# A change to a kernel

A Trainium2 kernel in raw Bass. Each change is traced through the code before it is run; then its result is given, and at the end why.

## The inputs

From the reference program:

~~~python
D_MODEL = 1024
BATCH = 1
SEQ = 512
DEPTH = 1
PLE_DIM = 256
MLA_HEADS = 4
QK_NOPE_DIM = 128
QK_ROPE_DIM = 64
QK_HEAD_DIM = QK_NOPE_DIM + QK_ROPE_DIM
V_HEAD_DIM = 128
Q_LORA_RANK = 256
KV_LORA_RANK = 128
ROPE_THETA = 10000.0
MLA_WIDTH = MLA_HEADS * V_HEAD_DIM
Q_BLOCK = 128
MLSTM_HEADS = 4
MLSTM_HEAD_DIM = 128
MLSTM_WIDTH = MLSTM_HEADS * MLSTM_HEAD_DIM
CONV_WIDTH = 4
CHUNK = 64
D_MIX = MLA_WIDTH + MLSTM_WIDTH
IN_SIZES = (Q_LORA_RANK, KV_LORA_RANK, QK_ROPE_DIM, MLSTM_WIDTH, MLSTM_WIDTH, MLSTM_WIDTH, MLSTM_WIDTH, MLSTM_HEADS, MLSTM_HEADS)
D_IN = sum(IN_SIZES)
D_FF = ((8 * D_MODEL + 3 * 256 - 1) // (3 * 256)) * 256
EPS = 1e-6
DIFF_HEADS = 4
DIFF_HEAD_DIM = 64
DIFF_WIDTH = DIFF_HEADS * 2 * DIFF_HEAD_DIM
FOX_HEADS = 8
FOX_HEAD_DIM = 64
FOX_WIDTH = FOX_HEADS * FOX_HEAD_DIM
MIX_WIDTH = DIFF_WIDTH + FOX_WIDTH
IN_COLS = 3 * DIFF_WIDTH + 3 * FOX_WIDTH + FOX_HEADS
D_FF_2 = 4 * D_MODEL
N_BUCKETS = 32
MAX_DISTANCE = 128
NEG = -1e30
def setup_inputs(seed=0):
    out = dict(first_inputs(seed))
    for name, value in second_inputs(seed + 1).items():
        if name != "x":
            out[name + "_2"] = value
    return out
def setup_inputs(seed=0):
    import zlib
    import numpy as np
    out = dict(_drawn_inputs(seed))
    spreads = {}
    factors = {'q_norm': 4.841,
     'kv_norm': 2.756,
     'conv_b': 14.835,
     'gate_bias_i': 200.0,
     'b_f_2': 48.032,
     'lam_q1_2': 200.0,
     'lam_k1_2': 4.229,
     'lam_q2_2': 120.336,
     'lam_k2_2': 21.592,
     'subln_g_2': 2.743,
     'mlstm_norm': 5.226}
    for name, (base, spread) in spreads.items():
        noise = np.random.default_rng([zlib.crc32(name.encode()), seed]).standard_normal(out[name].shape)
        drawn = base * np.exp(spread * noise) if base else spread * noise
        out[name] = __import__('jax').numpy.asarray(drawn.astype(out[name].dtype))
    for name, factor in factors.items():
        out[name] = (out[name] * factor).astype(out[name].dtype)
    return out
~~~

## The kernel

This version passes the check below. Parts that the changes do not touch are left out, as marked.

~~~python
import math
from contextlib import ExitStack
import numpy as np
import concourse.bass as bass
from concourse import mybir
F32 = mybir.dt.float32
F32R = mybir.dt.float32r
I32 = mybir.dt.int32
ALU = mybir.AluOpType
ACT = mybir.ActivationFunctionType
AXIS_X = mybir.AxisListType.X
P = 128
# ... lines 13 to 15 left out
KD = D // P
EPS = 1e-6
NEG = -1e30
Q_RANK, KV_RANK, ROPE, NOPE, MLA_V, MLA_H = 256, 128, 64, 128, 128, 4
ML_H, ML_D, ML_W, TAPS = 4, 128, 512, 4
FF1 = 2816
KF1 = FF1 // P
PLE = 256
C_KV, C_ROPE = Q_RANK, Q_RANK + KV_RANK
C_MQ = C_ROPE + ROPE
C_MK, C_MV, C_MO, C_MI = (C_MQ + n * ML_W for n in (1, 2, 3, 4))
C_MF = C_MI + ML_H
MLA_SCALE = float(np.float32((NOPE + ROPE) ** -0.5))
ML_SCALE = float(np.float32(ML_D ** -0.5))
# ... lines 30 to 37 left out
BUCKETS, MAX_DISTANCE = 32, 128
BIAS_W = 2 * P
DOWN = 2.0 ** -32
CLAMP = 2.0 ** 58
OVERFLOWS = 2.0 ** 28.5
SMALLEST = 2.0 ** -50
# ... lines 44 to 52 stand in the diff
          ("up_0_rest", HALF2 - 4), ("down_0", 2 * KD), ("up_1", HALF2), ("down_1", 2 * KD)]
GROUP = 4
SLAB0, NSLABS = {}, 0
for _name, _n in PHASES:
    SLAB0[_name] = NSLABS
    NSLABS += _n
SLAB0["glu"], SLAB0["up_0"] = SLAB0["glu_rest"] - GROUP, SLAB0["up_0_rest"] - GROUP
OUT1 = [SLAB0["out1"] + n for n in range(KD)]
# ... lines 61 to 63 left out
def out_slot(slabs, m):
    return slabs[m] % 2
def used_by(slabs, m):
    return slabs[m] + 1
# ... lines 68 to 81 left out
for _n, (_name, _t, _a) in enumerate(NORMS):
# ... lines 83 to 99 left out
H0 = {"attn_post": 0, "attn_post_b": KD, "ffn_post": 2 * KD, "ple": 3 * KD, "post_2": 4 * KD, "post_2_b": 5 * KD, "mlp_post_2": 6 * KD}
U0 = [0, KD, 3 * KD, 4 * KD, 5 * KD]
SPLITS = ([f"mv{t}" for t in range(ST)] + ["kpe0", "kpe1"] + CONV[0:2] + ["cq0", "cq1", "ckv"] + CONV[2:]
          + ["qpe0"] + [f"v{t}" for t in range(ST)] + ["kn0", "qn0", "kn1", "qn1", "qpe1", "kn2", "kn3", "qn2", "qn3"] + ["p0", "p1"]
          + ["dq0", "dk0"] + [f"bias{h}" for h in range(4)] + [f"dv{t}" for t in range(ST)]
          + ["dq1", "dk1", "dq2", "dk2", "dq3", "dk3", "fq0", "fk0", "fq1", "fk1"]
          + ["ncum"] + [f"fv{t}" for t in range(ST)] + ["fq2", "fk2", "fq3", "fk3"])
SPLIT_NO = {name: n for n, name in enumerate(SPLITS)}
# ... lines 108 to 116 left out
            return a, v
        v -= HEADS[a] * ST
def halves(key, *steps):
    return {step: (key, n * KD // 2, (n + 1) * KD // 2) for n, step in enumerate(steps)}
def quarters(key, first):
# ... lines 122 to 128 stand in the diff
                  for key in EXPANDED}
EXPANSION_BLOCK = {"qpe0": 0, "qpe1": 2, "v0": 4, "v1": 4, "v2": 4, "v3": 4, "kn0": 0, "kn1": 1, "kn2": 2, "kn3": 3, "qn0": 4, "qn1": 6,
# ... lines 131 to 146 stand in the diff
    f = FILLS[a].get(step)
    return f[0] if f and f[1] == 0 else None
def fill_ended(a, step):
    f = FILLS[a].get(step)
    return f[0] if f and f[2] == (KD // 2 if f[0][:2] == "oa" else KD) else None
PROJECTED = ["dq0", "dk0", "dq1", "dk1", "dq2", "dk2", "dq3", "dk3", "fq0", "fk0", "fq1", "fk1", "fq2", "fk2", "fq3", "fk3"]
# ... lines 153 to 189 left out
    return slice(j * HALF, (j + 1) * HALF)
def operand_tiles(key):
    h = int(key[2])
    return (df_tiles(h) if key[0] == "d" else FX_TILES[h])[key[1]]
def low_tiles(key):
# ... lines 195 to 201 stand in the diff
def at(n, it, per):
    return it * per + n
def at_head(a, step, lag):
    first = 0
    for other in PASSES[a] if a in PASSES else PASSES["first"]:
# ... lines 207 to 213 left out
def plan_psum(sem):
    uses, freed = {}, {}
    def use(key, bank, full, free, turns=1, step=0):
        uses[key] = (bank, freed.get(bank), full)
        freed[bank] = (free[0], free[1] + (turns - 1) * step)
    def slab(name, n=0):
        return (sem.slab_used, SLAB0[name] + n + 1)
# ... lines 221 to 224 left out
        use(("stat", name), bank_of, (sem.stat_ready, n + 1), (sem.root_done, n + 1))
        use(("spread", name), bank_of, (sem.spread_ready, n + 1), (used, value))
    def fill(key):
        own = SECOND_FILL_BANK if key in SECOND_FILLS else STAT_BANK
        if key[:2] == "oa":
# ... lines 230 to 235 stand in the diff
            n = EXPANDED.index(key)
            filled = slab(EXPANSION_SLAB[key]) if key in LAST_EXPANSION else (sem.expanded, sum(k not in LAST_EXPANSION for k in EXPANDED[:n + 1]))
            use(key, own, filled, (sem.rope_read, 2 + int(key[3])) if key[:3] == "qpe" else split(key))
        elif key == "mlstat":
            use(("stat", "ml"), STAT_BANK, (sem.stat_ready, NORM_NO["ml"] + 1), (sem.ml_mean, 1))
        elif key[:6] == "mlnorm":
            h = int(key[6])
            filled = (sem.spread_ready, NORM_NO["ml"] + 1) if h == ML_H - 1 else (sem.ml_spread, h + 1)
            use(("spread", f"ml{h}"), own, filled, (sem.head_normed, h + 1))
        else:
            use(key, own, slab(key), (sem.projected, PROJECTED.index(key) + 1))
    def attention(g):
        for step in range(units_of(g) + LAG_TAIL[g]):
            if fill_begun(g, step) and fill_begun(g, step) not in SECOND_FILLS:
# ... lines 250 to 264 left out
    def second_fills(g):
        for step in range(units_of(g) + LAG_TAIL[g]):
            if fill_begun(g, step) in SECOND_FILLS:
                fill(fill_begun(g, step))
    for t in range(ST):
        use(f"mv{t}", t, slab("mv", 3), split(f"mv{t}"))
    stat("attn_pre", sem.rstd_copied, 1)
    use("rg", 4, slab("rg"), (sem.rope_read, 1))
    use("lambda", 6, (sem.lambda_ready, 1), (sem.lambda_exp, 1))
    for n, name in enumerate(("cq0", "cq1", "ckv")):
        use(name, (5, 6, 0)[n], slab(name), (sem.rank_copied, n + 1))
    for n, name in enumerate(DENSE):
# ... lines 277 to 279 left out
        taken = (sem.gate_in, int(name[2]) + 1) if name[1] == "o" else (sem.conv_in, CONV.index(name) + 1)
        use(name, (1, 2, 3, 5, 6, 0, 1, 2, 3, 0, 6, 5)[n], slab(name), taken)
# ... lines 282 to 285 left out
    for m in range(KD - 2):
        use(("out1", m, 0), 1 + m % 2, (sem.slab_used, used_by(OUT1, m)), (sem.out_copied, m + 1))
    for m in (KD - 2, KD - 1):
        use(("out1", m, 0), 1 + m % 2, (sem.part_done, m - KD + 3), (sem.out_copied, m + 1))
    for m in (KD - 2, KD - 1):
        use(("out1", m, 1), 4 + m % 2, (sem.slab_used, used_by(OUT1, m)), (sem.out_copied, m + 3))
# ... lines 292 to 300 left out
    for i in range(4):
        use(("glu", i), (5, 6, 2, 3)[i], (sem.slab_used, SLAB0["glu"] + i + 1), glu_free(i), KF1 // 2, 2)
    for i in range(2):
        use(("down1", i), i, (sem.slab_used, SLAB0["down1"] + 3 * i + 3), (sem.out_copied, KD + 2 + i + 1), 4, 2)
    stat("ffn_post", sem.y_scaled, Y0["ffn_post"] + KD)
    for n in range(KD):
        use(f"proj{n}", (2, 3, 4, 5, 6, 0, 1, 2)[n], (sem.slab_used, SLAB0["proj"] + n // 4 + 1), (sem.proj_done, n + 1))
    for m in range(KD):
        use(("ple", m), (3, 4, 5, 6, 0, 1, 3, 4)[m], (sem.slab_used, SLAB0["ple"] + max(GROUP, m + 1)), (sem.ple_sigmoid, m + 1))
    stat("pre_2", sem.rstd_copied, 3)
    for n, name in enumerate(("dq0", "dk0", "dq1")):
        use(name, (5, 6, 4)[n], slab(name), (sem.projected, n + 1))
    for t in range(ST):
        use(f"dv{t}", t, slab("dv", 3), split(f"dv{t}"))
# ... lines 315 to 317 left out
    for t in range(ST):
        use(f"fv{t}", (2, 6, 3, 4)[t], slab("fv", 3), split(f"fv{t}"))
# ... lines 320 to 352 left out
class Semaphores:
    def __init__(self, new):
        self.slab_hi = new("slab_hi")
        self.slab_lo = new("slab_lo")
# ... lines 357 to 394 left out
        self.out_gate = new("out_gate")
        self.gate_in = new("gate_in")
# ... lines 397 to 468 left out
def build(nc, xT, pT_in, pos_in, cols_in, square_in, onehot_in, relb_in, stream, out):
    scratch = nc.dram_tensor("bias_rows", [DF_H, S], F32, kind="Internal").ap()
    decay_rows = nc.dram_tensor("decay_rows", [ML_H, S], F32, kind="Internal").ap()
    with ExitStack() as ctx:
        def sb(name, shape, dt):
            return ctx.enter_context(nc.sbuf_tensor(name, shape, dt))
# ... lines 475 to 511 left out
        sem = Semaphores(lambda name: ctx.enter_context(nc.semaphore(name)))
# ... lines 513 to 521 left out
        def full(eng, key, it=0, step=0):
# ... lines 523 to 579 left out
        def _(sp):
# ... lines 581 to 596 left out
            def twice(h):
                sp.wait_ge(sem.operand_lo, SPLIT_NO[f"dk{h}"] + 1)
                for j in range(2):
                    own, other = head_rows(j), head_rows(1 - j)
                    for tile in (df_tiles(h)["k"][j], df_tiles(h)["low"][j]):
                        sp.dma_start(arena[other, tile].bitcast(F32), arena[own, tile].bitcast(F32)).then_inc(key_twice[h], 16)
            def fox_query(p):
                sp.wait_ge(sem.operand_hi, SPLIT_NO[f"fq{p}"] + 1)
                for j in range(2):
                    own = head_rows(j)
                    sp.dma_start(arena[own, FX_TILES[p]["one"][j]].bitcast(F32), arena[own, FX_TILES[p]["q"][j]].bitcast(F32)).then_inc(fox_query_set[p], 16)
            def fox_key(p):
                sp.wait_ge(sem.operand_hi, SPLIT_NO[f"fk{p}"] + 1)
                for j in range(2):
                    own, other = head_rows(j), head_rows(1 - j)
                    sp.dma_start(arena[other, FX_TILES[p]["k"][j]].bitcast(F32), arena[own, FX_TILES[p]["k"][j]].bitcast(F32)).then_inc(fox_key_set[p], 16)
# ... lines 613 to 659 left out
        def _(pool):
# ... lines 661 to 688 left out
            for h in GATE_TANH.values():
                pool.wait_ge(sem.out_tanh, h - 1)
                nc.gpsimd.tensor_scalar(t(MO + h), t(MO + h), 1.0, 0.5, ALU.add, ALU.mult).then_inc(sem.out_gate, 1)
            pool.wait_ge(sem.hidden_scaled, KF1)
# ... lines 693 to 713 left out
        def _(pe):
# ... lines 715 to 723 left out
            def slab(n, slot, blk, width=P):
                return [w[:, slot, blk * P:blk * P + width] for w in (w_hi, w_lo)]
# ... lines 726 to 1022 left out
            def out1(m, c, part_, between=None):
# ... lines 1024 to 1026 left out
                for k in range(KD // 2 if begun else KD):
# ... lines 1028 to 1030 left out
                    last = three(o[:, part_], slab(0, out_slot(OUT1, m), k), pair(MIX_HI + k, MIX_LO + k, cols_=part_), k == 0 and not begun, k == last_k)
# ... lines 1032 to 1039 left out
            for m in range(KD - 2):
                out1(m, 0, slice(0, S)).then_inc(sem.slab_used, 1)
            for m in (KD - 2, KD - 1):
                out1(m, 0, EARLY).then_inc(sem.part_done, 1)
            out1(KD - 2, 1, LATE, at_place(3, stat, "attn_post")).then_inc(sem.slab_used, 1)
            out1(KD - 1, 1, LATE, at_place(0, spread, "attn_post")).then_inc(sem.slab_used, 1)
# ... lines 1046 to 1053 left out
            def glu(it):
                for i in range(4):
# ... lines 1056 to 1059 left out
                    for k in range(KD):
                        last = three(o[:, :], slab(0, slot, k), u(k), k == 0, k == KD - 1)
# ... lines 1062 to 1068 left out
            with pe.Fori(3, KF1 // 2) as it:
                glu(it)
            def down1(it):
                for i in range(2):
                    o = None
                    for n in range(3):
                        slot = arrived("down1", 3 * i + n, it, 6)
                        if n == 0:
                            key = ("down1", i)
# ... lines 1078 to 1080 left out
                        for k in range(SLAB * n, min(SLAB * n + SLAB, KF1)):
                            if first_turn(it) and i == 0:
                                pe.wait_ge(sem.hidden_lo, k + 1)
                            last = three(o[:, :], slab(0, slot, k % SLAB), pair(k, KF1 + k), k == 0, k == KF1 - 1)
                        last.then_inc(sem.slab_used, 1)
            down1(0)
            with pe.Fori(1, KD // 2) as it:
                down1(it)
            pe.wait_ge(sem.operand_lo, SPLIT_NO["p1"] + 1)
            for n in range(2):
                slot = arrived("proj", n)
                for m in range(4):
                    last = features(f"proj{4 * n + m}", slot, 2 * m, [u(6), u(7)])
# ... lines 1094 to 1098 left out
            group([("ple", m) for m in range(GROUP)], "ple", 2)
            for m in range(GROUP, KD):
                features(("ple", m), arrived("ple", m), 0, [gate_u(k) for k in range(KD)]).then_inc(sem.slab_used, 1)
            def first_projection(key, fresh, places):
                slot, o = arrived(key), claim(key)
                for k in range(KD):
                    if fresh:
                        u_ready(3, k)
                    last = three(o[:, :], slab(0, slot, k), u(k), k == 0, k == KD - 1)
# ... lines 1108 to 1115 left out
            def df_score(n, h, i):
# ... lines 1117 to 1123 left out
                for j in range(2):
                    o = claim(("score", "df", n, j))
                    queries = arena[:, df_tiles(h)["q"][j], i * P:w]
                    pe.matmul(o[:, 0:w], queries, arena[:, df_tiles(h)["k"][j], 0:w], start=True, stop=False)
                    pe.matmul(o[:, 0:w], queries, arena[:, df_tiles(h)["low"][j], 0:w], start=False, stop=False)
# ... lines 1129 to 1138 left out
            for n in range(KD // 2):
                slot = arrived("fv", n)
                for k in (2 * n, 2 * n + 1):
                    for i in range(ST):
                        o = claim(f"fv{i}") if k == 0 else bank[uses[f"fv{i}"][0]]
                        x = [part_[:, k, i * P:(i + 1) * P] for part_ in (u_hi, u_lo)]
                        last = three(o[:, :], x, slab(0, slot, (k % 2) * ST, S), k == 0, k == KD - 1)
# ... lines 1146 to 1150 left out
            def fx_score(n, h, i):
# ... lines 1152 to 1160 left out
                for queries, keys in (("q", "k"), ("one", "low")):
                    pe.matmul(o[:, 0:w], arena[:, FX_TILES[p][queries][j], i * P:w], arena[:, FX_TILES[p][keys][j], 0:w],
                              start=queries == "q", stop=False)
                pe.matmul(o[:, i * P:w], ident_r, mask_r, start=False, stop=True).then_inc(sem.score_ready, 1)
            attention("fx", {"fx": fx_score}, {"fx": lambda h, j: [fx_values(j)[:, h * P + n * FX_D:h * P + (n + 1) * FX_D] for n in range(2)]}, fx_fill)
            def ob(m, c, part_, between=None):
# ... lines 1167 to 1169 left out
                for k in range(KD // 2):
                    if (m, c) == (0, 0):
                        pe.wait_ge(sem.mix_lo, FX_SPLIT[2 * k + 1] + 1)
                    last = three(o[:, part_], slab(0, out_slot(OUT2B, m // 2), m % 2 * (KD // 2) + k), pair(MIX_HI + 4 + k, MIX_LO + 4 + k, cols_=part_), k == 0, k == KD // 2 - 1)
# ... lines 1174 to 1192 left out
            for half in range(2):
                first_loop = 0 if half else GROUP // 2
                peeled = 1 if half else 3 * GROUP // 2
                def up(it, half=half, first_loop=first_loop):
                    for i in range(2):
# ... lines 1198 to 1203 left out
                        for k in range(KD):
                            last = three(o[:, :], slab(0, slot, k), u(k), k == 0, k == KD - 1)
# ... lines 1206 to 1214 left out
                def down(it, tiles_=range(2), half=half):
                    for i in tiles_:
                        o = None
                        for n in range(2):
# ... lines 1219 to 1225 left out
                            for k in range(SLAB * n, SLAB * n + SLAB):
                                if first_turn(it) and i == 0:
                                    pe.wait_ge(sem.hidden_lo, KF1 + half * HALF2 + k + 1)
                                last = three(o[:, :], slab(0, slot, k % SLAB), pair(k, HALF2 + k), k == 0, k == HALF2 - 1)
# ... lines 1230 to 1235 left out
            for c, part_ in enumerate(PARTS):
                o = claim(("last", c))
                for k in range(HALF2):
# ... lines 1239 to 1241 left out
                    last = three(o[:, part_], slab(0, slot, k % SLAB), pair(k, HALF2 + k, cols_=part_), k == 0, k == HALF2 - 1)
# ... lines 1243 to 1257 left out
        def _(act):
            def slab_hi(s, it=0, step=0):
                s += 1
                if isinstance(it, int) and at(s, it, step) >= NSLABS:
                    return
                act.wait_ge(slab_loaded[s % 2], at((s // 2 + 1) * 16, it, step // 2 * 16))
                if s >= 2:
                    act.wait_ge(sem.slab_used, at(s - 1, it, step))
                nc.scalar.activation(w_hi[:, s % 2], raw[:, s % 2], ACT.Copy).then_inc(sem.slab_hi, 1)
            def out_hi(slabs, m):
                slab_hi(slabs[m] - 1)
# ... lines 1269 to 1273 left out
            def stacked_hi(name, pair_, src, scale=1.0):
                for j in range(2):
                    own = head_rows(j)
                    ins = nc.scalar.activation(arena[own, pair_[j]], src[own, :], ACT.Copy, scale=scale)
                ins.then_inc(sem.operand_hi, 1)
            def root(name, width, eps="eps"):
                i = token_tiles(name)
                own = slice(i[0], i[-1] + 1)
                o = full(act, ("stat", name))
                sums = o[:, i[0] * P::P] if name == "mlp_post_2_b" else o[:, own]
                nc.scalar.activation(roots[:, RSTD0[name], own], sums, ACT.Sqrt, scale=1.0 / width, bias=col(eps)).then_inc(sem.root_done, 1)
# ... lines 1285 to 1309 left out
            def pre_hi_by_parts(r, name, norm, gain, between, begun=0):
                for c, part_ in enumerate(PARTS):
# ... lines 1312 to 1401 left out
            slab_hi(SLAB0[DENSE[0]])
            rank_square(2)
            def convolved(n):
                h, keys = n // 2, n % 2
                acc = conv_tile(n)
                act.wait_ge(sem.conv_done, n + 1)
                nc.scalar.activation(acc, acc, ACT.Silu).then_inc(sem.conv_silu, 1)
                act.wait_ge(sem.conv_silu, n + 1)
                operand_hi(CONV[n], ar((KH if keys else QH) + h), acc, ML_SCALE if keys else 1.0)
            def out_gates(*heads):
                for h in heads:
# ... lines 1413 to 1420 stand in the diff
                if name[1] == "o":
                    continue
                if name == "mq2":
                    out_gates(0, 1)
                n = CONV.index(name)
# ... lines 1426 to 1439 left out
                if n == 2:
                    for k, name in enumerate(("cq0", "cq1", "ckv")):
# ... lines 1442 to 1476 left out
            def first_head(step):
                if step in ROTARY_SPLIT:
                    n = ROTARY_SPLIT[step]
                    act.wait_ge(sem.rope_added, 2 + n)
                    stacked_hi(f"qpe{n}", A_QPE[2 * n:2 * n + 2], t(TMP), MLA_SCALE)
                if step in GATE_TANH:
                    h = GATE_TANH[step]
                    act.wait_ge(sem.gate_in, h + 1)
# ... lines 1485 to 1491 left out
            def first_convert(step):
                if step in FIRST_CONVERT:
                    slab_hi(SLAB0[FIRST_CONVERT[step]])
# ... lines 1495 to 1497 left out
            def copy_and_square(name, norm, slabs, it):
                for i in range(2):
                    for n in range(slabs):
                        slab_hi(SLAB0[name] + slabs * i + n, it, 2 * slabs)
                    o = full(act, (name, i), it, 2 * slabs)
# ... lines 1503 to 1508 left out
            def out1(m, c, part_):
                o = full(act, ("out1", m, c))
# ... lines 1511 to 1514 left out
            for m in range(KD - 2):
                out_hi(OUT1, m + 2)
                out1(m, 0, slice(0, S))
                if m + 1 < GROUP:
                    aside_hi(FIRST["glu"][m + 1])
            for m in (KD - 2, KD - 1):
                out1(m, 0, EARLY)
            root("attn_post", D)
            out1(KD - 2, 1, LATE)
            part_hi("attn_post", "ffn_pre_norm", 0, 0)
            out1(KD - 1, 1, LATE)
# ... lines 1526 to 1551 left out
            with act.Fori(3, KF1 // 2) as it:
                glu(it)
            nc.scalar.activation(root_table[:, :], col("one"), ACT.Sqrt)
            copy_and_square("down1", "ffn_post", 3, 0)
# ... lines 1556 to 1558 left out
            with act.Fori(1, KD // 2) as it:
                copy_and_square("down1", "ffn_post", 3, it)
            slab_hi(SLAB0["proj"])
# ... lines 1562 to 1565 left out
            def keep_projection(*tiles_):
                for n in tiles_:
                    act.wait_ge(sem.y_scaled, Y0["ffn_post"] + n + 1)
                    nc.scalar.activation(t(n), full(act, f"proj{n}")[:, :], ACT.Copy).then_inc(sem.proj_done, 1)
            gate_hi(0)
            slab_hi(SLAB0["proj"] + 1)
# ... lines 1572 to 1575 left out
            slab_hi(SLAB0["ple"])
# ... lines 1577 to 1579 left out
            slab_hi(SLAB0["ple"] + 1)
# ... lines 1581 to 1584 left out
            slab_hi(SLAB0["ple"] + 2)
            gate_hi(7)
            slab_hi(SLAB0["ple"] + 3)
            def next_hi(k):
                act.wait_ge(sem.h_done, H0["ple"] + k + 1)
                nc.scalar.activation(u_hi[:, k], h_sb[:, k], ACT.Copy, scale=col("ln_attn_pre_2", k)).then_inc(sem.u_hi, 1)
                nc.scalar.activation(t(k), h_sb[:, k], ACT.Square).then_inc(sem.sq_done, 1)
            def gate(m):
                o = full(act, ("ple", m))
                if m >= 2:
                    act.wait_ge(sem.h_done, H0["ple"] + m - 1)
# ... lines 1596 to 1598 left out
            slab_hi(SLAB0["ple"] + 4)
# ... lines 1600 to 1603 left out
            slab_hi(SLAB0["ple"] + 5)
# ... lines 1605 to 1607 left out
            slab_hi(SLAB0["ple"] + 6)
# ... lines 1609 to 1611 left out
            slab_hi(SLAB0["ple"] + 7)
# ... lines 1613 to 1674 left out
            def fx_head(step):
                h = at_head("fx", step, LAG_HEAD["fx"])
                if h == FX_H - 1:
                    own = fx_split_rows(h)
                    nc.scalar.activation(arena[own, MIX_HI + 4 + h // 2], full(act, ("ctx", "fx", h))[head_rows(0), :], ACT.Copy).then_inc(sem.mix_hi, 1)
# ... lines 1680 to 1683 left out
                if h in FX_SPLIT:
                    own = fx_split_rows(h)
                    act.wait_ge(sem.ctx_summed, h + 1)
                    nc.scalar.activation(arena[own, MIX_HI + 4 + h // 2], tiles[own, MO + h // 2], ACT.Copy).then_inc(sem.mix_hi, 1)
# ... lines 1688 to 1727 left out
            for half in range(2):
                first = KF1 + half * HALF2
# ... lines 1730 to 1762 left out
            for c, (name, part_) in enumerate((("mlp_post_2", EARLY), ("mlp_post_2_b", LATE))):
# ... lines 1764 to 1771 left out
        def _(dve):
# ... lines 1773 to 1785 left out
            def slab_lo(s, it=0, step=0):
                s += 1
                if isinstance(it, int) and at(s, it, step) >= NSLABS:
                    return
                dve.wait_ge(sem.slab_hi, at(s + 1, it, step))
                low(w_lo[:, s % 2], raw[:, s % 2], w_hi[:, s % 2]).then_inc(sem.slab_lo, 1)
            def out_lo(slabs, m):
                slab_lo(slabs[m] - 1)
# ... lines 1794 to 1799 left out
            def stacked_lo(name, hi, lo, src, scale, swap):
                dve.wait_ge(sem.operand_hi, SPLIT_NO[name] + 1)
                for j in range(2):
                    own = head_rows(j)
                    ins = low(arena[head_rows(1 - j) if swap else own, lo[j]], src[own, :], arena[own, hi[j]], scale)
# ... lines 1805 to 1828 left out
            def inverse_root(name):
                n = RSTD0[name]
                dve.wait_ge(sem.root_done, NORM_NO[name] + 1)
                if name not in ("ml", "df"):
                    i = token_tiles(name)
                    own = slice(i[0], i[-1] + 1)
                    nc.vector.reciprocal(rstds[:, n, own], roots[:, n, own]).then_inc(sem.rstd_done, 1)
# ... lines 1836 to 1879 left out
            def post_norm_by_parts(name, gain, r, pre_gain, between):
                for c, part_ in enumerate(PARTS):
                    own = name + "_b" * c
                    factor = rstd(own)
# ... lines 1884 to 1887 left out
                    def scaled(k):
                        if k >= 2:
                            dve.wait_ge(sem.h_done, H0[own] + k - 1)
                        stt(tiles[:, TMP + k % 2, part_], tiles[:, k, part_], col(gain, k), factor[:, part_], ALU.mult, ALU.mult).then_inc(sem.y_scaled, 1)
                    def added(k):
                        dve.wait_ge(sem.y_scaled, Y0[own] + k + 1)
# ... lines 1894 to 1981 left out
            def rotary_angles():
# ... lines 1983 to 1994 left out
                bound = float(np.float32(3.1415925))
# ... lines 1996 to 2049 left out
            slab_lo(SLAB0[DENSE[0]])
# ... lines 2051 to 2053 left out
            def convolved(n):
                h, keys = n // 2, n % 2
                dve.wait_ge(sem.conv_silu, n + 1)
                operand_lo(CONV[n], ar((KL if keys else QL) + h), conv_tile(n), ar((KH if keys else QH) + h), ML_SCALE if keys else 1.0)
# ... lines 2058 to 2062 left out
                stt(early[:, RANK_RAW[2]], early[:, RANK_RAW[2]], col("kv_norm"), factor[:, :], ALU.mult, ALU.mult).then_inc(sem.rank_scaled, 1)
            def out_gate(h):
                tt(t(MO + h), full(dve, f"mo{h}")[:, :], t(RSTD), ALU.mult).then_inc(sem.gate_in, 1)
            def near_bias():
                dve.wait_ge(sem.bias_row, 1)
                nc.vector.tensor_scalar(bias_rows[:, 0:BIAS_W], bias_rows[:, 0:BIAS_W], bias_rows[:, S - 1:S], None, ALU.subtract)
                nc.vector.memset(bias_rows[:, BIAS_W:S - 1], NEG).then_inc(sem.bias_near, 1)
            for i, name in enumerate(DENSE):
                if name[1] == "o":
# ... lines 2072 to 2079 stand in the diff
                acc, o = conv_tile(n), conv_input(n)
                z = full(dve, CONV[n])
                if n >= 2:
                    dve.wait_ge(sem.conv_done, n - 1)
                tt(o, z[:, :], t(RSTD), ALU.mult).then_inc(sem.conv_in, 1)
                slab_lo(SLAB0[name] + 1)
# ... lines 2086 to 2094 left out
                if n:
                    convolved(n - 1)
                if n == 7:
                    convolved(7)
                if n == 1:
                    ranks_scaled()
                elif n == 2:
                    for k, name in enumerate(("cq0", "cq1", "ckv")):
                        operand_lo(name, ar(RANK_LOW[k]), early[:, RANK_RAW[k]], ar(RANK[k]))
            dve.wait_ge(sem.gate_cols_done, 1)
            def qpe_taken(key):
                n, swapped = divmod(int(key[3]), 2)
                if not swapped:
                    dve.wait_ge(sem.operand_lo, SPLIT_NO["qpe0" if n else "kpe1"] + 1)
                tt(t(TMP + swapped), full(dve, key)[:, :], early[:, SIN if swapped else COS], ALU.mult).then_inc(sem.rope_read, 1)
                if swapped:
# ... lines 2111 to 2117 stand in the diff
                    stt(every, full(dve, ("stat", "ml"))[:, 0:ML_H * ST], 1.0 / ML_D, guard, ALU.mult, ALU.add).then_inc(sem.ml_mean, 1)
                    inverse_root("ml")
                elif key[:6] == "mlnorm":
                    ml_normed(int(key[6]))
            def first_split(key):
                if key[0] == "v":
# ... lines 2124 to 2161 left out
            def first_contexts(step):
                h = at_head("ml", step, LAG_HEAD["ml"])
                if h is not None:
                    dve.wait_ge(sem.sq_done, SQ0["ml"] + h + 1)
                    dve.wait_ge(sem.out_gate, h + 1)
# ... lines 2167 to 2169 left out
            def first_head(step):
                if step == ML_STAT - 3:
                    ml_guard()
                if step - 1 in ROTARY_SPLIT:
                    n = ROTARY_SPLIT[step - 1]
                    both = A_QPE[2 * n:2 * n + 2]
                    stacked_lo(f"qpe{n}", both, both, t(TMP), MLA_SCALE, swap=True)
# ... lines 2177 to 2182 left out
            def first_convert(step):
                if step - 1 in FIRST_CONVERT:
                    slab_lo(SLAB0[FIRST_CONVERT[step - 1]])
# ... lines 2186 to 2189 left out
            def sum_squares(name, norm, slabs, it):
                for i in range(2):
                    for n in range(slabs):
                        slab_lo(SLAB0[name] + slabs * i + n, it, 2 * slabs)
# ... lines 2194 to 2218 left out
            def glu(it):
                for i in range(4):
# ... lines 2221 to 2233 left out
                    else:
# ... lines 2235 to 2238 left out
                        hidden(m, m, KF1, 0, it)
# ... lines 2240 to 2243 left out
            with dve.Fori(3, KF1 // 2) as it:
                glu(it)
            clear_sum("ffn_post")
            sum_squares("down1", "ffn_post", 3, 0)
            for k in range(2):
                operand_lo(f"p{k}", u_lo[:, 6 + k], t(TMP + k), u_hi[:, 6 + k])
            with dve.Fori(1, KD // 2 - 1) as it:
                sum_squares("down1", "ffn_post", 3, it)
            sum_squares("down1", "ffn_post", 3, KD // 2 - 1)
            slab_lo(SLAB0["proj"])
            inverse_root("ffn_post")
            def then_ple(k):
                if k == 1:
                    slab_lo(SLAB0["proj"] + 1)
                dve.wait_ge(sem.u_hi, U0[2] + k + 1)
                low(arena[:, KD + k], h_sb[:, k], arena[:, k]).then_inc(sem.u_lo, 1)
                if k in (2, 4, 6, 7):
                    slab_lo(SLAB0["ple"] + k // 2 - (k < KD - 1))
# ... lines 2262 to 2265 left out
            def ple(m):
# ... lines 2267 to 2271 left out
            ple(0)
            slab_lo(SLAB0["ple"] + 4)
            ple(1)
            next_lo(0)
            ple(2)
            next_lo(1)
            slab_lo(SLAB0["ple"] + 5)
            ple(3)
            next_lo(2)
            ple(4)
            next_lo(3)
            slab_lo(SLAB0["ple"] + 6)
            ple(5)
# ... lines 2285 to 2287 left out
            slab_lo(SLAB0["ple"] + 7)
            ple(6)
            add_all("pre_2", 2, 3)
            next_lo(6)
            ple(7)
# ... lines 2293 to 2305 left out
            def projected_lo(key):
                scale = {"dq": DF_SCALE, "fq": FX_SCALE}.get(key[:2], 1.0)
                queries = key[1] == "q"
                stacked_lo(key, operand_tiles(key), operand_tiles(key) if queries else low_tiles(key), t(TMP), scale, swap=queries)
# ... lines 2310 to 2384 left out
            def fx_head(step):
                h = at_head("fx", step, LAG_HEAD["fx"])
                if h is not None:
                    o, own, p = full(dve, ("ctx", "fx", h)), head_rows(h % 2), h // 2
                    if h == FX_H - 1:
                        mix_low(FX_SPLIT[h], own, 4 + p, o[head_rows(0), :])
                    else:
                        dve.wait_ge(sem.ctx_taken, h + 1)
                        tt(tiles[own, MO + p], tiles[own, MO + p], o[own, :], ALU.add).then_inc(sem.ctx_summed, 1)
                h = at_head("fx", step - 2, LAG_HEAD["fx"])
                if h in FX_SPLIT:
                    own, p = fx_split_rows(h), h // 2
                    mix_low(FX_SPLIT[h], own, 4 + p, tiles[own, MO + p])
# ... lines 2398 to 2445 left out
            for half in range(2):
                first = KF1 + half * HALF2
# ... lines 2448 to 2494 left out
            for c, (name, part_) in enumerate((("mlp_post_2", EARLY), ("mlp_post_2_b", LATE))):
# ... lines 2496 to 2505 left out
def blocks(w, rows, columns):
    return np.concatenate([w[r * P:(r + 1) * P, c] for r in rows for c in columns], axis=1)
# ... lines 2508 to 2513 left out
def each_tile(w, c, width):
    return [slab for n in range(c, c + width, P) for slab in by_feature(w, slice(n, n + P))]
def pack(i):
    w = i["w_in"]
    zeros = np.zeros((D, P), np.float32)
# ... lines 2519 to 2522 left out
    swap = np.r_[ROPE // 2:ROPE, 0:ROPE // 2]
    slabs = by_token(w, C_MV) + by_feature(gates1, slice(0, P)) + each_tile(w, 0, Q_RANK + KV_RANK)
    for name in DENSE:
        slabs += each_tile(w, {"q": C_MQ, "k": C_MK, "o": C_MO}[name[1]] + int(name[2]) * P, P)
    uq, ukv, head, head_kv = i["w_uq"], i["w_ukv"], NOPE + ROPE, NOPE + MLA_V
    def rotary(n):
        return [blocks(uq, range(2), [np.concatenate([h * head + NOPE + order for h in (2 * n, 2 * n + 1)])]) for order in (np.arange(ROPE), swap)]
    def queries(h):
# ... lines 2531 to 2537 stand in the diff
    set_aside = list(first)
    for w in gate_up[GROUP:]:
        slabs += by_feature(w, slice(0, P))
    slabs += each_tile(i["w_down"], 0, D)
    for c in (0, D // 2):
        slabs.append(np.concatenate([blocks(i["w_ple_proj"], range(2), [slice(n, n + P)]) for n in range(c, c + D // 2, P)], axis=1))
    slabs += by_group(i["w_ple_gate"]) + each_tile(i["w_ple_gate"], GROUP * P, D - GROUP * P)
    w = i["w_in_2"]
    for h in range(4):
        slabs += each_tile(w, h * P, P) + each_tile(w, W2 + h * P, P)
        if h == 0:
            slabs += by_token(w, 2 * W2)
    gates2[:, 0:FX_H] = w[:, 6 * W2:6 * W2 + FX_H]
    fox = [each_tile(w, 3 * W2 + h * P, P) + each_tile(w, 4 * W2 + h * P, P) for h in range(4)]
    slabs += fox[0] + by_feature(gates2, slice(0, P)) + fox[1] + by_token(w, 5 * W2) + fox[2] + fox[3]
    o = [np.concatenate([blocks(i["w_out_2"], range(4 * half, 4 * half + 4), [slice(n * P, (n + 1) * P)]) for n in (m, m + 1)], axis=1)
         for half in range(2) for m in range(0, KD, 2)]
    first = by_group(i["w_up_2"])
    slabs += o
    set_aside += first
    for half in range(2):
        first = GROUP * P if half == 0 else FF2 // 2
        slabs += each_tile(i["w_up_2"], first, (half + 1) * FF2 // 2 - first)
        slabs += each_tile(i["w_down_2"][half * FF2 // 2:(half + 1) * FF2 // 2], 0, D)
    stream = np.zeros((NSLABS + NASIDE, P, SLAB * P), np.float32)
    assert len(slabs) == NSLABS and len(set_aside) == NASIDE
    for n, s in enumerate(slabs + set_aside):
        stream[n, :, :s.shape[1]] = s
    return stream
def columns(i):
    c = np.zeros((P, NCOLS), np.float32)
    def put(name, v):
        v = np.ascontiguousarray(v).reshape(-1, P).T
# ... lines 2571 to 2578 left out
    for n, name in enumerate(("lam_q1_2", "lam_q2_2", "lam_k1_2", "lam_k2_2")):
# ... lines 2580 to 2583 left out
    n = np.arange(P) % (ROPE // 2)
    c[:, COLS["inv_freq"]] = np.float32(10000.0) ** (-(2 * n).astype(np.float32) / np.float32(ROPE))
    c[:, COLS["sign"]] = np.where(np.arange(P) % ROPE < ROPE // 2, -1.0, 1.0)
# ... lines 2587 to 2590 left out
def bucket_of(dist):
    exact = BUCKETS // 2
    d = np.maximum(dist, 1).astype(np.float32)
    large = exact + (np.log(d / np.float32(exact)) / np.float32(math.log(MAX_DISTANCE / exact)) * np.float32(BUCKETS - exact))
    return np.where(dist < exact, dist, np.minimum(large.astype(np.int32), BUCKETS - 1))
def kernel(**inputs):
# ... lines 2597 to 2599 left out
    for name, a in inputs.items():
        a = np.asarray(a)
        i[name.removesuffix("_2") + "_2" if name.endswith("_2") else name] = a[0] if name not in ("rel_bias_2",) else a
    far = np.arange(S)[None, :]
    dist = BIAS_W - 1 - far
    onehot = ((bucket_of(np.maximum(dist, 0)) == np.arange(BUCKETS)[:, None]) & (dist >= 0)).astype(np.float32)
    onehot[BUCKETS - 1, S - 1] = 1.0
    square = np.zeros((P, 3, P), np.float32)
    square[:, 0] = np.eye(P, dtype=np.float32)
    square[:, 1] = np.triu(np.full((P, P), NEG, np.float32), 1)
    square[:, 2] = square[::-1, 0]
    arrays = {
        "xT": np.ascontiguousarray(i["x"].T), "pT": np.ascontiguousarray(i["p"][0].T), "positions": i["positions"],
        "columns": columns(i), "square": square, "onehot": onehot, "rel_bias": np.ascontiguousarray(i["rel_bias_2"]), "stream": pack(i),
# ... lines 2614 to 2619 left out
    return np.ascontiguousarray(r.results[0]["out_hT"].T)[None]
~~~

## The check

Each version is built for the chip and then run in the instruction-level simulator with its race detector on. The run must end, and the outputs must be finite and agree with the reference within bounds. A version can fail by a data race, a semaphore race, a deadlock, NaN or inf, wrong values, a read of memory that it has not written, or a refusal by the build. The simulator fills memory that was never written with NaN and refuses most reads of bytes that still belong to an earlier tile. The race detector takes semaphore waits and drains, with what follows from them, as order. Queue order serves between TensorE's matmuls and transposes, except in the row-tile case below; on another engine it does not order a compute instruction's write after an earlier compute instruction's read, whatever the distance. It also counts as data races, when nothing orders them, two engines on one PSUM bank and 32-partition quadrant, reads included; two matmuls from different row tiles of one tiling mode into one bank and quadrant; and two Pool instructions in which different Q7 cores both read or both write the same 16 partitions, the cores being counted from each operand's start partition. A wait on an engine's compute instruction covers its earlier compute instructions. Most reads of SBUF or PSUM bytes last written under another tensor's name are refused, padding included.

## Change 1, to the kernel above

~~~diff
--- before.py
+++ after.py
@@ -44,9 +44,9 @@
 WARM = 4
 SLAB = 8
 CONV = [f"m{c}{h}" for h in range(ML_H) for c in "qk"]
-DENSE = [f"m{c}{h}" for h in range(ML_H) for c in "qko"[:2 + (h < 2)]] + ["mo2", "mo3"]
+DENSE = [f"m{c}{h}" for h in range(ML_H) for c in "qko"[:2 + (h < 2)]] + ["mo2"]
 PHASES = [("mv", 4), ("rg", 1), ("cq0", 1), ("cq1", 1), ("ckv", 1)] + [(key, 1) for key in DENSE] + [
-          ("exp0", 1), ("exp1", 1), ("exp2", 1), ("out1", KD), ("glu_rest", 2 * KF1 - 4), ("down1", 3 * KD), ("proj", 2), ("ple", KD),
+          ("mo3", 1), ("exp0", 1), ("exp1", 1), ("exp2", 1), ("out1", KD), ("glu_rest", 2 * KF1 - 4), ("down1", 3 * KD), ("proj", 2), ("ple", KD),
           ("dq0", 1), ("dk0", 1), ("dv", 4), ("dq1", 1), ("dk1", 1), ("dq2", 1), ("dk2", 1), ("dq3", 1), ("dk3", 1),
           ("fq0", 1), ("fk0", 1), ("gates2", 1), ("fq1", 1), ("fk1", 1), ("fv", 4),
           ("fq2", 1), ("fk2", 1), ("fq3", 1), ("fk3", 1), ("out2a", KD // 2), ("out2b", KD // 2),
@@ -122,7 +122,7 @@
     return {first + n: (key, 2 * n, 2 * n + 2) for n in range(4)}
 def eighth(m, step):
     return {step + n: (f"oa{m}", 2 * n, 2 * n + 2) for n in range(2)}
-EXPANSIONS = {0: "qpe0", 1: "qpe1", 3: "v0", 5: "v1", 7: "v2", 8: "v3", 10: "kn0", 11: "qn0", 13: "kn1", 14: "qn1",
+EXPANSIONS = {4: "qpe0", 5: "qpe1", 6: "v0", 7: "v1", 8: "v2", 9: "v3", 11: "kn0", 12: "qn0", 13: "kn1", 14: "qn1",
               16: "qpe2", 17: "qpe3", 19: "kn2", 20: "kn3", 21: "qn2", 23: "qn3"}
 EXPANDED = list(EXPANSIONS.values())
 EXPANSION_SLAB = {key: ("exp0", "exp1", "exp2")[(key in ("kn0", "kn1", "kn2", "kn3", "qn0", "qn1")) + 2 * (key in ("qpe2", "qpe3", "qn2", "qn3"))]
@@ -131,16 +131,18 @@
                    "qpe2": 0, "qpe3": 2, "qn2": 4, "qn3": 6}
 LAST_EXPANSION = ("v3", "kn3", "qn3")
 ML_STAT, ML_SPREAD = 24, 26
-GATE_TANH = {4: 2, 10: 3}
+LAST_GATE_AT = (0, 1, 2, 3)
+GATE_TANH = {4: 2, 9: 3}
 FILLS = {"first": ({step: (key, 0, KD) for step, key in EXPANSIONS.items()}
+                   | {step: ("mo3", 2 * n, 2 * n + 2) for n, step in enumerate(LAST_GATE_AT)}
                    | {ML_STAT: ("mlstat", 0, KD)} | {ML_SPREAD + h: (f"mlnorm{h}", 0, KD) for h in range(ML_H)}
                    | {32: ("out1_0", 4, 6), 33: ("out1_0", 6, 8), 34: ("out1_1", 4, 6), 35: ("out1_1", 6, 8)}),
          "df": (halves("dk1", 0, 1) | halves("dq2", 2, 3) | halves("dk2", 4, 5) | halves("dq3", 6, 7) | halves("dk3", 8, 9)
                 | halves("fq0", 10, 11) | halves("fk0", 12, 13) | halves("gates2", 14, 15) | halves("fq1", 16, 17) | halves("fk1", 18, 19)),
          "fx": (quarters("fq2", 0) | quarters("fk2", 4) | quarters("fq3", 8) | quarters("fk3", 12)
                 | eighth(0, 16) | eighth(1, 18) | eighth(2, 20) | eighth(3, 23) | eighth(4, 25) | eighth(5, 28) | eighth(6, 31) | eighth(7, 34))}
-FIRST_CONVERT = {5: "exp0", 10: "exp1", 22: "exp2"}
-ROTARY_SPLIT = {3: 0, 19: 1}
+FIRST_CONVERT = {6: "exp0", 10: "exp1", 22: "exp2"}
+ROTARY_SPLIT = {7: 0, 19: 1}
 SECOND_OUT = 24
 ASIDE_HI, ASIDE_LO = 34, 35
 def fill_begun(a, step):
@@ -195,7 +197,7 @@
     h = int(key[2])
     return (df_tiles(h) if key[0] == "d" else FX_TILES[h])["low"]
 PROB, MO, TMP, SSUM, SQ, RSTD, NTILES = 0, 4, 8, 10, 11, 13, 14
-SECOND_FILL_BANK, SECOND_FILLS = 6, ("qpe1", "v1", "v3", "qn0", "qn1", "qpe3", "kn3", "qn3", "mlnorm0", "mlnorm2", "fk2", "fk3", "oa1", "oa3", "oa5", "oa7")
+SECOND_FILL_BANK, SECOND_FILLS = 6, ("qpe0", "v0", "v2", "qn0", "qn1", "qpe3", "kn3", "qn3", "mlnorm0", "mlnorm2", "fk2", "fk3", "oa1", "oa3", "oa5", "oa7")
 PT_BANKS, STAT_BANK = {"ml": (3, 4), "mla": (3, 4), "df": (3, 4), "fx": (2, 3, 4)}, 7
 SCORE_BANKS = {"ml": (2, 0, 1), "mla": (0, 1, 2), "df": (0, 1, 2, 6), "fx": (0, 1)}
 CTX_BANKS = {"ml": (5,), "mla": (5,), "df": (5,), "fx": (5,)}
@@ -230,6 +232,8 @@
             m = int(key[2])
             filled = (sem.slab_used, SLAB0["out2a"] + m // 2 + 1) if m % 2 else (sem.part_ready, m // 2 + 1)
             use(key, own, filled, (sem.part_kept, m + 1))
+        elif key == "mo3":
+            use(key, own, slab(key), (sem.gate_in, ML_H))
         elif key == "gates2":
             use(key, STAT_BANK, slab(key), (sem.forget_in, 1))
         elif key in EXPANDED:
@@ -1413,8 +1417,7 @@
                     act.wait_ge(sem.gate_in, h + 1)
                     nc.scalar.activation(t(MO + h), t(MO + h), ACT.Sigmoid).then_inc(sem.out_gate, 1)
             for i, name in enumerate(DENSE):
-                if i < len(DENSE) - 1:
-                    slab_hi(SLAB0[name] + 1)
+                slab_hi(SLAB0[name] + 1)
                 if i == 0:
                     root("cq", Q_RANK)
                     root("ckv", KV_RANK)
@@ -2072,8 +2075,7 @@
                     if name == "mo3":
                         near_bias()
                     out_gate(int(name[2]))
-                    if i < len(DENSE) - 1:
-                        slab_lo(SLAB0[name] + 1)
+                    slab_lo(SLAB0[name] + 1)
                     continue
                 n = CONV.index(name)
                 h = n % 2 * ML_H + n // 2
@@ -2111,7 +2113,9 @@
                     dve.wait_ge(sem.rope_read, 3 + 2 * n)
                     tt(t(TMP), t(TMP), t(TMP + 1), ALU.add).then_inc(sem.rope_added, 1)
             def first_taken(key):
-                if key[:3] == "qpe":
+                if key == "mo3":
+                    out_gate(ML_H - 1)
+                elif key[:3] == "qpe":
                     qpe_taken(key)
                 elif key == "mlstat":
                     every = rstds[:, RSTD0["ml"]:RSTD0["ml"] + ML_H].rearrange("p h n -> p (h n)")
@@ -2531,7 +2535,8 @@
         return blocks(uq, range(2), [slice(h * head, h * head + NOPE)])
     values = [ukv[:, h * head_kv + NOPE:(h + 1) * head_kv] for h in range(MLA_H)]
     keys = [ukv[:, h * head_kv:h * head_kv + NOPE] for h in range(MLA_H)]
-    slabs += [np.concatenate(x, axis=1) for x in (rotary(0) + values, keys + [queries(0), queries(1)], rotary(1) + [queries(2), queries(3)])]
+    expansions = [np.concatenate(x, axis=1) for x in (rotary(0) + values, keys + [queries(0), queries(1)], rotary(1) + [queries(2), queries(3)])]
+    slabs += each_tile(w, C_MO + 3 * P, P) + expansions
     gate_up = [w[:, n:n + P] for n in range(0, FF1, P) for w in (i["w_gate"], i["w_up"])]
     o, first = each_tile(i["w_out"], 0, D), by_group(np.concatenate(gate_up[:GROUP], axis=1))
     slabs += o
~~~

### Trace

1. The diff, in order.
- `DENSE` loses `"mo3"`; `PHASES` places `("mo3", 1)` before `exp0`.
- `EXPANSIONS` moves the early keys: `qpe0` 0 to 4, `qpe1` 1 to 5, `v0..v3` to 6..9, `kn0`, `qn0` to 11, 12.
- `LAST_GATE_AT` is new; `GATE_TANH` has gate 3 at step 9; `FILLS["first"]` gains four quarters of `mo3` at steps 0..3.
- `FIRST_CONVERT` moves `exp0` to 6; `ROTARY_SPLIT` moves pair 0 to 7.
- `SECOND_FILLS` (bank 6) takes `qpe0`, `v0`, `v2` in place of `qpe1`, `v1`, `v3`.
- `plan_psum.fill` plans `mo3` in its own bank, freed by `gate_in` at `ML_H`.
- The ScalarE and VectorE `DENSE` loops drop the guard on the slab conversion.
- `first_taken` calls `out_gate(ML_H - 1)` for `mo3`.
- `pack` inserts the `mo3` slab before the expansions.

2. Does the stream still match the slab numbers? `DENSE` was mq0 mk0 mo0 mq1 mk1 mo1 mq2 mk2 mq3 mk3 mo2 mo3, 12 names. It is now 11, with `mo3` next in `PHASES`. The totals and the order are unchanged. `each_tile(w, C_MO + 3 * P, P)` gives one slab, cut at the same columns that the loop used with `int(name[2]) * P`. At that line `w` must still be `w_in`; the diff's context reassigns it nowhere between, and `gate_up` uses `i["w_gate"]` directly. The stream matches.

3. Is a slab converted twice or skipped? `slab_hi(s)` begins with `s += 1`. The call before the loop converts mk0. Iteration `i` then converts slab DENSE[i]+2. Before, the guard stopped after `i = 10` (mo2), which converted mo2+2 = exp0. Now `i` ends at 10 with no guard, and its conversion is again exp0. `FIRST_CONVERT` then converts exp1 at step 6, exp2 at 10 and out1's first at 22. Each slab is converted once.

4. Can those conversions be met? exp1 needs `slab_used` through the slab two before it, which is mo3. Its last quarter is at step 3, before 6. exp2 needs exp0 finished: `v3` is at step 9, before 10. The first out1 slab needs exp1 finished: `kn3` is at 20, before 22. `kn0` at 11 reads exp1, converted at 6; `qpe2` at 16 reads exp2, converted at 10. No cycle comes from these steps.

5. Does the bank plan hold? The list `(1, 2, 3, 5, 6, 0, 1, 2, 3, 0, 6, 5)[n]` has 12 entries and 11 are used; mo2 has bank 6. `mo3` is not in `SECOND_FILLS`, so it takes `STAT_BANK` 7. `filled` is `slab("mo3")`, and the bank is free at `gate_in` = 4. DVE performs gates 0, 1, 2 in the loop and 3 in `first_taken`, so 4 is reached. `qpe0` takes bank 6 after mo2, which is released at `gate_in` 3. `qpe1` takes bank 7 after mo3. `v0`, `v2` take 6 and `v1`, `v3` take 7, then kn0 7, qn0 6, kn1 7, qn1 6. `plan_psum` chains each bank through `freed`. The four quarters of mo3 cover k = 0..7, and `fill_ended` answers at step 3, where the third field equals KD = 8. TensorE's own fill code is left out.

6. Do the order numbers hold? `EXPANDED` keeps its order qpe0, qpe1, v0.., kn0, qn0, kn1, qn1, so `sem.expanded` counts are the same. `SPLITS` lists qpe0, v0..v3, kn0, qn0, kn1, qn1, in step with it. `ROTARY_SPLIT` at 7 stands two steps after qpe1 at 5, where before it stood at 3 after 1.

7. Does the gate of head 3 get its sigmoid? ScalarE's `first_head` waits `sem.gate_in, h + 1` = 4 at step 9, and VectorE raises it around step 3. Pool takes `GATE_TANH.values()` as 2, 3, as before. The product reads `t(RSTD)` later than before; the lines that might overwrite that tile in between are left out, so this stays undecided.

8. What else hung on `name == "mo3"` in the loops? In VectorE's loop the context kept by the diff reads:
`if name == "mo3":` / `near_bias()` / `out_gate(int(name[2]))`.
The loop is `for i, name in enumerate(DENSE)`. Its "o" names are now mo0, mo1, mo2. The test is never true, so `near_bias()` is not traced there.

9. Does the new path make that call up? `first_taken` for `mo3` does only `out_gate(ML_H - 1)`, and `out_gate` is a single `tt(...)` with `then_inc(sem.gate_in, 1)`. No other printed line calls `near_bias`. The left-out lines are unchanged, and the passing version already called it once in the loop; a second hidden call would have subtracted `bias_rows[:, S - 1:S]` twice and raised `bias_near` twice.

10. What did the lost call supply? Three things: the wait `sem.bias_row, 1`; the subtraction over `bias_rows[:, 0:BIAS_W]`; and the memset of columns 256 to S - 2 to `NEG`, whose `.then_inc(sem.bias_near, 1)` is the only printed increment of that semaphore. `bias_near` now stays at 0. The consumer is the code that moves the rows on through the DRAM tensor `bias_rows`, from which the `bias{h}` splits draw. Its wait line is left out. The semaphore exists to order a VectorE write before another engine's read, and the engines are otherwise unsynchronized. In the overview, the Trainium skill says that engines synchronize only through semaphores. The passing version was clean under the race detector, so some wait that covers the memset must stand before that reader, most likely one on `bias_near` ≥ 1.

11. With that wait unmet, the issuing engine stops there. If it is SP, its later slab loads stop too, `slab_loaded` stops rising, and ScalarE's `slab_hi` waits for ever, then VectorE and TensorE. If it is another queue, the diff-attention bias never arrives and the second block stalls.

12. Remaining place: could a fault be met earlier? New operands are the same kinds as before: `tt` from PSUM with one PSUM input into SBUF, on VectorE. `MO + 3` is written by the same instruction as before, only later, and its readers wait on `gate_in`, directly or through `out_tanh` and `out_gate`. No earlier printed failure is found.

13. Weighing. The stream, slab order, banks and gate counts close on the printed lines. The lost `near_bias()` is certain on every schedule: its increment never happens, and the wait that it answers cannot pass. Were there no such wait, the missing subtraction and `NEG` fill would give wrong values, but a cross-engine reader with no wait at all that covers the memset would have raced before. The forecast is that the run stops in a deadlock on `bias_near`.

Verdict before the run: it deadlocks (chance of passing: 4 in 100).

### Result

The version deadlocked.

~~~text
DeadlockException: Deadlock detected!
simulate(): machine quiescent with 19 timeline(s) still parked — deadlock:
  core 0 I-10571: parked on SemWait { wait: SyncWait { sync_type: semaphore, id: 101, ant_name: Some("slab_lo"), wait_mode: sem_ge_reg, wait_value: None, wait_reg: Some("SP_tmp_71") }, receive_overhead_ns: 0 }
  core 0 I-1300: parked on SemWait { wait: SyncWait { sync_type: semaphore, id: 156, ant_name: Some("ml_kept"), wait_mode: sem_ge_imm, wait_value: Some(3), wait_reg: None }, receive_overhead_ns: 12 }
  core 0 I-340: parked on SemWait { wait: SyncWait { sync_type: semaphore, id: 212, ant_name: Some("bias_near"), wait_mode: sem_ge_imm, wait_value: Some(1), wait_reg: None }, receive_overhead_ns: 8 }
  core 0 I-6524: parked on SemWait { wait: SyncWait { sync_type: semaphore, id: 143, ant_name: Some("negmax_done"), wait_mode: sem_ge_imm, wait_value: Some(3), wait_reg: None }, receive_overhead_ns: 8 }
  core 0 I-8463: parked on SemWait { wait: SyncWait { sync_type: semaphore, id: 140, ant_name: Some("out_gate"), wait_mode: sem_ge_imm, wait_value: Some(3), wait_reg: None }, receive_overhead_ns: 7 }
[cut]
~~~

## Trying a fix

Steps 8 to 10 found it. I-340 waits for `bias_near` 1, the increment of the lost `near_bias()`. The `out_gate` 3 wait at I-8463 likely follows, with Pool held at I-340. The list is cut. The call belongs beside mo3's new `out_gate` in `first_taken`.

~~~diff
--- before.py
+++ after.py
@@ -2073,6 +2073,4 @@
             for i, name in enumerate(DENSE):
                 if name[1] == "o":
-                    if name == "mo3":
-                        near_bias()
                     out_gate(int(name[2]))
                     slab_lo(SLAB0[name] + 1)
@@ -2115,4 +2113,5 @@
             def first_taken(key):
                 if key == "mo3":
+                    near_bias()
                     out_gate(ML_H - 1)
                 elif key[:3] == "qpe":
~~~

`first_taken` sees `mo3` once, so `bias_row` is awaited, the rows are shifted and filled once, and `bias_near` reaches 1. The `out_gate` 3 wait suggests that VectorE had already passed mo3 when it parked, so the later call should close no cycle. What remains is a fault that the deadlock hid: the later read of `t(RSTD)` for gate 3, or a reuse of the memory of `bias_rows`. Chance of passing: 80 in 100.

The patched version passed the check.

The run confirms that one `near_bias()` in `first_taken` ends the deadlock and that none of the forecast's risks shows there; the patched version was not run on a chip. The patch cures the fault and keeps the late gate. It gives up only the earlier place of the bias rows in VectorE's order. After the loop, before `dve.wait_ge(sem.gate_cols_done, 1)`, would likely serve too. A printed Pool line raises `out_gate`, but that Pool is the engine held at I-340 rests on left-out lines.

## Why change 1 failed

The deciding rule comes from the code: a `wait_ge` of 1 needs one increment, and a call keyed on a list entry goes when the entry does. Before the change `"mo3"` stood in `DENSE`, so VectorE's loop met its test exactly once. The Trainium skill's page on debugging hangs lists an unsatisfiable semaphore wait as a cause, so a chip would hang as well (not run).

The trace in hindsight. Steps 8 to 10 decided it. Step 11 is false where it puts the stall of its other-queue branch in the second block: the message has `out_gate` ≥ 3 and `ml_kept` ≥ 3 unmet, so the first block already stalls. Its SP branch did not occur either, since SP is parked on `slab_lo`. Step 10 inferred the left-out wait on `bias_near`; I-340 confirms it. Step 7 left a later overwrite of `t(RSTD)` open, and step 5 noted that TensorE's fill code is left out. The patched version keeps the late gate and the new bank plan, so the check finds no fault in either. The slab, bank and gate counts recompute as stated.

To carry over. When an item is taken out of a list that a loop walks, search each loop over that list for branches keyed on its name, and check that every side call there, with its semaphore increment, is still issued as often as before.
